# A change to a kernel

A Trainium2 kernel in Tile. Each change is traced through the code before it is run; then its result is given, and at the end why.

## The inputs

From the reference program:

~~~python
D_MODEL = 1024
BATCH = 1
SEQ = 512
DEPTH = 2
DEC_BATCH = 8
DEC_SEQ = 8
PAST_LEN = 4096
PAGE_SIZE = 128
N_MIXERS = 2
N_SSM_LAYERS = (DEPTH + 1) // 2
N_CONV_LAYERS = DEPTH // 2
GROUP_SIZE = 16
N_GROUPS = D_MODEL // GROUP_SIZE
P_STATE = 64
D_CONV = D_MODEL
CONV_W = 3
D_FF = 4 * D_MODEL
EPS = 1e-6
DT_MIN = 1e-3
DT_MAX = 1e-1
kernel_name = "s5_shortconv_macaron_decode_step"
~~~

The reference program's inputs, by name, type and shape:

~~~text
x_prompt: float32 [1, 512, 1024]
x_sample: float32 [8, 8, 1024]
state_ssm_re: float32 [1, 8, 64, 64]
state_ssm_im: float32 [1, 8, 64, 64]
cache_conv: float32 [1, 8, 2, 1024]
norm_g: float32 [2, 3, 1024]
final_norm_g: float32 [1024]
ffn_w_gate_up: float32 [2, 2, 1024, 8192]
ffn_w_down: float32 [2, 2, 4096, 1024]
ssm_lam_re: float32 [1, 64, 64]
ssm_lam_im: float32 [1, 64, 64]
ssm_log_dt: float32 [1, 64]
ssm_b_re: float32 [1, 64, 64, 16]
ssm_b_im: float32 [1, 64, 64, 16]
ssm_c_re: float32 [1, 64, 16, 64]
ssm_c_im: float32 [1, 64, 16, 64]
ssm_d: float32 [1, 1024]
ssm_w_glu: float32 [1, 1024, 2048]
conv_w_in: float32 [1, 1024, 3072]
conv_w: float32 [1, 3, 1024]
conv_w_out: float32 [1, 1024, 1024]
~~~

## The kernel

This version passes the check below. Parts that the changes do not touch are left out, as marked.

~~~python
from contextlib import ExitStack
import concourse.bass as bass
import concourse.tile as tile
from concourse import mybir
from concourse.masks import make_identity
from concourse._compat import with_exitstack
F32 = mybir.dt.float32
F32R = mybir.dt.float32r
I32 = mybir.dt.int32
AF = mybir.ActivationFunctionType
ALU = mybir.AluOpType
MUL, ADD, SUB = ALU.mult, ALU.add, ALU.subtract
P = 128
D = 1024
NT = 8
FF = 4096
TC = 8
NS = 8
NK = 64
W = NS + NK
N = TC * W
NH = N // 2
G = 64
NP = 64
PAIRS = 32
EPS = 1e-6
MAGIC = 12582912.0
@with_exitstack
def trunk_kernel(ctx: ExitStack, tc: tile.TileContext, a, o):
    nc = tc.nc
    V, S, T, GP, SP = nc.vector, nc.scalar, nc.tensor, nc.gpsimd, nc.sync
    const = ctx.enter_context(tc.tile_pool(name="const", bufs=1))
    actp = ctx.enter_context(tc.tile_pool(name="actp", bufs=18))
    rawp = ctx.enter_context(tc.tile_pool(name="rawp", bufs=3))
    wp = ctx.enter_context(tc.tile_pool(name="wp", bufs=3))
    tmp = ctx.enter_context(tc.tile_pool(name="tmp", bufs=6))
    stp = ctx.enter_context(tc.tile_pool(name="stp", bufs=1))
    psp = ctx.enter_context(tc.tile_pool(name="psp", bufs=4, space=bass.MemoryType.PSUM))
    dram = ctx.enter_context(tc.tile_pool(name="dram", bufs=1, space=bass.MemoryType.DRAM))
    ctx.enter_context(tc.manual_schedule())
    uid = [0]
    def nm(s):
        uid[0] += 1
        return f"{s}_{uid[0]}"
    def ctile(shape, dt, name):
        return const.tile(shape, dt, name=name, tag=name)
    def act(shape=(P, 2, N), dt=F32R, name="act"):
        return actp.tile(list(shape), dt, name=nm(name), tag="act")
    def tmpt(shape=(P, N), name="tmp"):
        return tmp.tile(list(shape), F32, name=nm(name), tag="tmp")
    def psum():
        return psp.tile([P, 2, 512], F32, name=nm("ps"), tag="ps")
    def h2(t):
        return t.rearrange("p (b n) -> p b n", b=2)
    def raw32(t):
        return t.bitcast(F32)
# ... lines 57 to 77 stand in the diff
    GF, GD, GW = 6, 7, 8
# ... lines 79 to 116 stand in the diff
        return u
    state = {}
    def square_in(i):
        if i == 0:
            state["acc"] = stp.tile([P, N], F32, name=nm("acc"), tag="acc")
            S.activation(state["acc"], x[:, i], AF.Square)
        else:
            t = tmpt(name="sq")
            S.activation(t, x[:, i], AF.Square)
            V.tensor_add(state["acc"], state["acc"], t)
    def scaled_in(i, g):
        t = act(name="xg")
        S.activation(t[:, 0], x[:, i], AF.Copy, scale=g)
# ... lines 130 to 143 stand in the diff
        S.activation(r, v, AF.Ln)
        S.activation(r, r, AF.Exp, scale=-0.5)
        n = tmpt(name="newt")
        V.tensor_mul(n, r, r)
        V.tensor_mul(n, n, v)
        V.tensor_scalar(n, n, -0.5, 1.5, op0=MUL, op1=ADD)
        rs = stp.tile([P, N], F32, name=nm("rstd"), tag="rstd")
        V.tensor_mul(rs, r, n)
        state["rstd"] = rs
    def ffn(l, f, after):
        wgu, wd = a["ffn_w_gate_up"][l, f], a["ffn_w_down"][l, f]
        hs, gates = {}, {}
# ... lines 156 to 158 left out
                V.tensor_mul(h2(t), ps[:, :, :NH], h2(state["rstd"]))
# ... lines 160 to 165 left out
                V.tensor_mul(h2(t), ps[:, :, :NH], h2(state["rstd"]))
# ... lines 167 to 178 left out
        def gu_pair(d):
            ug = unit(wgu[:, d * P:(d + 2) * P], 8, 2 * P)
            uu = unit(wgu[:, FF + d * P:FF + (d + 2) * P], 8, 2 * P)
            xs = lambda: state["xg"]
            out = []
# ... lines 184 to 191 stand in the diff
            for hf in range(2):
                u = unit(wd[c * 512:(c + 1) * 512, hf * 512:(hf + 1) * 512], 4, 512)
                for s in range(2):
# ... lines 195 to 201 stand in the diff
                steps.extend(down_steps(c - 1))
            steps.extend(gu_pair(4 * c + 2))
# ... lines 204 to 230 stand in the diff
    wt_d = dram.tile([NT, P, 1024], F32, name="wt_d")
    z_d = dram.tile([NT, P, 15, 16], F32, name="z_d")
    pw_d = dram.tile([2, TC, PAIRS, P], F32, name="pw_d")
    bb_d = dram.tile([2, 16, PAIRS, P], F32, name="bb_d")
    u_d = dram.tile([NT, P, N], F32, name="u_d")
    y_d = dram.tile([NT, 8, P, W], F32, name="y_d")
# ... lines 237 to 240 left out
    ts_ = V.tensor_scalar
    stt = V.scalar_tensor_tensor
    def exp_exact(out, z, t1, t2):
        ts_(t1, z, 88.0, -87.0, op0=ALU.min, op1=ALU.max)
        ts_(t2, t1, 1.4426950408889634, MAGIC, op0=MUL, op1=ADD)
# ... lines 246 to 248 left out
        ts_(exi, t2, 127.0, 8388608.0, op0=ADD, op1=MUL)
# ... lines 250 to 252 left out
        stt(out, out, 1.0, exi.bitcast(F32), op0=ADD, op1=MUL)
    def bg_load():
        rows = act([96, P], F32, "lamrows")
        GP.dma_start(rows[0:32], a["ssm_lam_re"][0].rearrange("(t g) p -> t (g p)", g=2))
        GP.dma_start(rows[32:64], a["ssm_lam_im"][0].rearrange("(t g) p -> t (g p)", g=2))
        dl = act([96, 2], F32, "ldt")
        GP.dma_start(dl[64:96], a["ssm_log_dt"][0].rearrange("(t g) -> t g", g=2))
# ... lines 260 to 273 stand in the diff
        state["lr"], state["li"] = par[:, 0], par[:, 1]
        V.tensor_copy(par, ps[:, 0, 0:96].rearrange("p (a t) -> p a t", a=3))
        state["dt"] = sm()
        state["t"] = [sm() for _ in range(6)]
        t = state["t"]
        exp_exact(state["dt"], par[:, 2], t[0], t[1])
    def bg_mag():
# ... lines 281 to 285 left out
    def bg_trig():
        th = state["th"]
        m, r, z, s, c, e = state["t"]
        ts_(m, th, 0.6366197723675814, MAGIC, op0=MUL, op1=ADD)
# ... lines 290 to 297 left out
        stt(s, s, 1.0, r, op0=ADD, op1=MUL)
# ... lines 299 to 302 left out
        ts_(c, c, 1.0, None, op0=ADD)
    def bg_quadrant():
        m, r, z, s, c, e = state["t"]
        ts_(z, m, 0.25, -0.375, op0=MUL, op1=ADD)
        ts_(z, z, MAGIC, None, op0=ADD)
# ... lines 308 to 310 left out
        ts_(q1, m, 1.0, None, op0=ALU.is_equal)
        ts_(ge2, m, 2.0, None, op0=ALU.is_ge)
        ts_(z, m, 2.0, None, op0=ALU.is_equal)
        ts_(od, m, 3.0, None, op0=ALU.is_equal)
# ... lines 315 to 336 left out
    def bg_powers():
# ... lines 338 to 349 left out
    def bg_fcoef():
# ... lines 351 to 372 left out
    def bg_unit_powers():
        er, ei, mg = state["c1"], state["s1"], state["mag"]
        t1, t2 = state["t"][0], state["t"][1]
        for _ in range(3):
# ... lines 377 to 405 left out
    def bg_bbar():
# ... lines 407 to 414 left out
    def bg_bb_out():
        bb = state["bb"]
        for q in range(2):
            ps = psum()
            for u in range(4):
                T.transpose(ps[:, 0, u * P:(u + 1) * P],
                            bb[:, q, u * 8:(u + 1) * 8].rearrange("p t c -> p (t c)"), ident)
            t = tmpt([P, 4, P], "bbT")
# ... lines 423 to 433 stand in the diff
                            rev[:, u * 4:(u + 1) * 4].rearrange("p j t -> p (j t)"), ident)
            t = tmpt([P, 2, P], "pwT")
            S.activation(t.rearrange("p u x -> p (u x)"), ps[:, 0, 0:256], AF.Copy)
            GP.dma_start(pw_d[q].rearrange("(u j) t x -> (j t) u x", u=2), t)
    def bg_ws_load(i):
        def go():
            pr = act([P, 2, 512], F32, "pri")
            br = act([P, 2, 512], F32, "bri")
            for q in range(2):
                s = pw_d[q, 0, 4 * i:4 * i + 4, :]
                GP.dma_start(pr[:, q], bass.AP(tensor=s.tensor, offset=s.offset,
                                               ap=[[0, 16], [PAIRS * P, TC], [1, 512]]))
                s = bb_d[q, 0, 4 * i:4 * i + 4, :]
                GP.dma_start(br[:, q], bass.AP(tensor=s.tensor, offset=s.offset,
                                               ap=[[PAIRS * P, 16], [0, TC], [1, 512]]))
            state["ws", i] = (pr, br)
        return go
    def bg_ws(i):
        def go():
            pr, br = state.pop(("ws", i))
            ws = act([P, 2, 512], F32, "ws")
            t1, t2 = tmpt(name="wst")[:, :512], tmpt(name="wst")[:, :512]
            cmul(ws[:, 0], ws[:, 1], pr[:, 0], pr[:, 1], br[:, 0], br[:, 1], t1, t2)
            GP.dma_start(ws_d[i], ws.rearrange("p a b -> p (a b)"))
        return go
    def bg_c_load():
        c_in = act([P, 2, 4, P], F32, "c_in")
        for q, s in enumerate(("ssm_c_re", "ssm_c_im")):
            v = a[s][0].rearrange("(u t g) c p -> u g t c p", u=4, g=2)
            for u in range(4):
                for g in range(2):
                    GP.dma_start(c_in[:, q, u, g * NP:(g + 1) * NP], v[u, g])
        state["c_in"] = c_in
# ... lines 467 to 473 stand in the diff
        state["cc"] = cc
        for q in range(2):
            ps = psum()
            for u in range(4):
                T.transpose(ps[:, 0, u * P:(u + 1) * P], state["c_in"][:, q, u], ident)
            S.activation(cc[:, q].rearrange("p t c -> p (t c)"), ps[:, 0, :], AF.Copy)
    def bg_q(i):
        def go():
            cc = state["cc"]
            sl = slice(4 * i, 4 * i + 4)
            q = act([P, 2, 4, 16, 9], F32, "q")
            state["q", i] = q
            sh = [P, 4, 16, 9]
            cr, ci = (cc[:, k, sl, :, None].to_broadcast(sh) for k in range(2))
            pr, pi = (t[:, sl, None, :].to_broadcast(sh) for t in (pwr, pwi))
            t1, t2 = (tmpt(name="qt").rearrange("p (t c n) -> p t c n", t=4, c=16) for _ in range(2))
            V.tensor_mul(t1, cr, pr)
            V.tensor_mul(t2, ci, pi)
            V.tensor_sub(q[:, 0], t1, t2)
            V.tensor_mul(t1, cr, pi)
            V.tensor_mul(t2, ci, pr)
            stt(q[:, 1], t1, -1.0, t2, op0=MUL, op1=SUB)
            bd, bb = bdiag[i % 2], state["bb"]
            for g in range(2):
                s = slice(g * NP, (g + 1) * NP)
                S.activation(bd[s, :, :, g], bb[s, :, sl], AF.Copy)
        return go
    def bg_lag(i):
        def go():
            q, bd = state["q", i], bdiag[i % 2]
            wy = act([P, 2, 4, 16, TC], F32, "wy")
            for k in range(2):
# ... lines 506 to 513 stand in the diff
                             start=k == 0, stop=k == 1)
            kk = tmpt([P, TC, 16], "lagk")
            stt(kk[:, 0], dmask, gcol(GD, i), ps[:, 0, 0:16], op0=MUL, op1=ADD)
            S.activation(kk[:, 1:], ps[:, 0, 16:P].rearrange("p (n c) -> p n c", c=16), AF.Copy)
            GP.dma_start(z_d[i, :, 7:15], kk)
        return go
    def bg_toep(i):
        def go():
            t = act([P, 8, TC, 16], F32, "toep")
            state["toep", i] = t
            zv = z_d[i].rearrange("(g c) l d -> c g l d", c=16)
            tv = t.rearrange("(c j) g n d -> j c g n d", j=TC)
            for j in range(TC):
                GP.dma_start(tv[j], zv[:, :, 7 - j:15 - j, :])
        return go
    def bg_toep_out(i):
        def go():
            t = state.pop(("toep", i))
            w = act([P, 8, 16, TC], F32, "toepp")
            S.activation(w, t.rearrange("p g n d -> p g d n"), AF.Copy)
            GP.dma_start(wt_d[i], w.rearrange("p g d n -> p (g d n)"))
        return go
    def bg_s0_load():
# ... lines 537 to 541 left out
    def bg_s0():
        ps = psum()
        for q in range(4):
            T.transpose(ps[:, 0, q * P:(q + 1) * P], state["s0in"][:, q], ident)
        for q in range(2):
            V.tensor_copy(s0[:, q], ps[:, 0, q * 256:(q + 1) * 256].rearrange("p (s t) -> p t s", t=PAIRS))
        b = [P, PAIRS, NS]
        ar, ai = (t[:, :, 8:9].to_broadcast(b) for t in (pwr, pwi))
# ... lines 550 to 602 stand in the diff
        c2 = cosT[:, None, sl].to_broadcast([P, 2, 4, NK])
        def t512(name):
            return tmpt(name=name)[:, :512].rearrange("p (q t k) -> p q t k", q=2, t=4)
        Sv = pv[:, :, :, NS:W]
        v, t2 = t512("v"), t512("t2")
# ... lines 608 to 617 stand in the diff
                                 v[:, q].rearrange("p t k -> p (t k)"), 0.0, op0=MUL, op1=ADD)
        V.tensor_mul(v, g, c2)
        V.tensor_mul(t2[:, 0], g[:, 1], s)
# ... lines 621 to 643 stand in the diff
    def ssm_split(i):
# ... lines 645 to 671 stand in the diff
            for u in range(2):
                T.transpose(ps[:, 0, (2 * q + u) * P:(2 * q + u + 1) * P],
                            ns[:, q, 4 * u:4 * u + 4].rearrange("p s t -> p (s t)"), ident)
        t = tmpt([P, 4, P], "nsout")
        S.activation(t.rearrange("p a b -> p (a b)"), ps[:, 0, :], AF.Copy)
        for q, n in enumerate(("new_re_s", "new_im_s")):
            GP.dma_start(o[n][0].rearrange("(u s) (t g) p -> (s t) u (g p)", u=2, g=2), t[:, 2 * q:2 * q + 2])
        ps = psum()
# ... lines 680 to 685 left out
    def glu():
# ... lines 687 to 700 left out
        xs = lambda: state["xg"]
        first = len(steps)
        for i in range(0, NT, 2):
            ua = unit(w[:, i * P:(i + 2) * P], 8, 2 * P)
            ub = unit(w[:, D + i * P:D + (i + 2) * P], 8, 2 * P)
# ... lines 706 to 723 stand in the diff
            S.activation(cache, ps[:, 0, 0:P].rearrange("p (i e) -> p i e", e=16), AF.Copy)
        def scaled(key):
            def go(ps):
                t = tmpt(name="cv")
                V.tensor_mul(h2(t), ps[:, :, :NH], h2(state["rstd"]))
                g[key] = t
            return go
# ... lines 731 to 737 stand in the diff
                S.activation(head[:, :, 0:NS], cache[:, i].rearrange("p (s w) -> p w s", w=2), AF.Copy)
                tail = zp[:, 8 * W:].rearrange("p (w k) -> p w k", w=2)
                S.activation(head[:, :, NS + 1:], tail[:, :, NS:W - 1], AF.Copy)
                zl = zlast[:, i].rearrange("p (w e) -> p w e", w=2)
                S.activation(zl[:, :, 0:NS], tail[:, :, 0:NS], AF.Copy)
                S.activation(zl[:, :, NS:], tail[:, :, W - 1:], AF.Copy)
# ... lines 744 to 765 left out
        def rows_out():
# ... lines 767 to 776 left out
        xs = lambda: state["xg"]
        first = len(steps)
        for i in range(0, NT, 2):
            uc = unit(w_in[:, D + i * P:D + (i + 2) * P], 8, 2 * P)
            uv = unit(w_in[:, 2 * D + i * P:2 * D + (i + 2) * P], 8, 2 * P)
            for s in range(2):
                steps.append(Step(uc, s, xs, [scaled(("c", i + s))]))
                steps.append(Step(uv, s, xs, [value(i + s)]))
# ... lines 785 to 880 stand in the diff
_OUTS = [("y_prompt", (1, 512, 1024)), ("y_sample", (8, 8, 1024)),
         ("new_re_p", (1, 1, 64, 64)), ("new_im_p", (1, 1, 64, 64)), ("new_conv_p", (1, 1, 2, 1024)),
         ("new_re_s", (1, 8, 64, 64)), ("new_im_s", (1, 8, 64, 64)), ("new_conv_s", (1, 8, 2, 1024))]
def kernel(**inputs):
# ... lines 885 to 901 left out
~~~

## The check

Each version is built for the chip and then run in the instruction-level simulator with its race detector on. The run must end, and the outputs must be finite and agree with the reference within bounds. A version can fail by a data race, a semaphore race, a deadlock, NaN or inf, wrong values, a read of memory that it has not written, or a refusal by the build. The simulator fills memory that was never written with NaN and refuses most reads of bytes that still belong to an earlier tile. Tile gives a tile its slot at its first write; tiles of one tag take their slots in the order in which the code first writes them, while other ready work may be reordered; a deadlock over slots is found when the kernel is built.

## Change 1, to the kernel above

~~~diff
--- before.py
+++ after.py
@@ -57,21 +57,14 @@
     x = ctile([P, NT, N], F32, "x")
     ident = ctile([P, P], F32, "ident")
     make_identity(nc, ident)
-    ones = ctile([P, P], F32R, "ones")
-    GP.memset(raw32(ones), 1.0)
-    xin = []
-    for j in range(TC):
-        t = act([W, D], F32, "xin")
-        q = (SP, S)[j % 2]
-        q.dma_start(t[:NS], a["x_sample"][:, j, :])
-        q.dma_start(t[NS:], a["x_prompt"][0].rearrange("(k j) d -> j k d", j=TC)[j])
-        xin.append(t)
+    ones = ctile([P, P], F32, "ones")
+    GP.memset(ones, 1.0)
     NV = 88
     prow = act([NV, P], F32, "prow")
-    GP.dma_start(prow[0:48], a["norm_g"].rearrange("l n (i p) -> (l n i) p", p=P))
-    GP.dma_start(prow[48:56], a["final_norm_g"].rearrange("(i p) -> i p", p=P))
-    GP.dma_start(prow[56:64], a["ssm_d"].rearrange("l (i p) -> (l i) p", p=P))
-    GP.dma_start(prow[64:88], a["conv_w"].rearrange("l w (i p) -> (l w i) p", p=P))
+    S.dma_start(prow[0:48], a["norm_g"].rearrange("l n (i p) -> (l n i) p", p=P))
+    S.dma_start(prow[48:56], a["final_norm_g"].rearrange("(i p) -> i p", p=P))
+    S.dma_start(prow[56:64], a["ssm_d"].rearrange("l (i p) -> (l i) p", p=P))
+    S.dma_start(prow[64:88], a["conv_w"].rearrange("l w (i p) -> (l w i) p", p=P))
     vecs = ctile([P, NV], F32, "vecs")
     def gcol(n, i):
         return vecs[:, n * 8 + i:n * 8 + i + 1]
@@ -79,38 +72,54 @@
     class Unit:
         def __init__(self, src, nk, w):
             self.src, self.nk, self.w, self.left = src, nk, w, w * nk // D
-        def load(self):
-            self.t = rawp.tile([P, 2048], F32, name=nm("raw"), tag="raw")
-            self.v = self.t[:, :self.nk * self.w].rearrange("p (k m) -> p k m", k=self.nk)
-            SP.dma_start(self.v, self.src.rearrange("(k p) m -> p k m", p=P))
+        def load(self, part=None):
+            if part in (None, 0):
+                self.t = rawp.tile([P, 2048], F32, name=nm("raw"), tag="raw")
+                self.v = self.t[:, :self.nk * self.w].rearrange("p (k m) -> p k m", k=self.nk)
+            h = D // self.nk
+            c = slice(0, self.w) if part is None else slice(part * h, part * h + h)
+            SP.dma_start(self.v[:, :, c], self.src.rearrange("(k p) m -> p k m", p=P)[:, :, c])
     class Step:
-        def __init__(self, unit, sub, rhs, evac, pre=None, post=None):
-            self.unit, self.sub, self.rhs, self.evac = unit, sub, rhs, evac
-            self.pre, self.post = pre, post
+        def __init__(self, unit, sub, rhs, evac, post=None):
+            self.unit, self.sub, self.rhs, self.evac, self.post = unit, sub, rhs, evac, post
             self.nk = unit.nk
             self.nm = 8 // unit.nk
-        def split(self):
+            self.ps = None
+            self.k_major = False
+        def split(self, pool=None):
             w = D // self.nk
             src = self.unit.v[:, :, self.sub * w:(self.sub + 1) * w]
-            self.wh = wp.tile([P, self.nk, w], F32R, name=nm("wh"), tag="wh")
-            self.wl = wp.tile([P, self.nk, w], F32R, name=nm("wl"), tag="wl")
+            if pool:
+                self.wh, self.wl = (pool((P, self.nk, w), F32R, n) for n in ("wh", "wl"))
+            else:
+                self.wh = wp.tile([P, self.nk, w], F32R, name=nm("wh"), tag="wh")
+                self.wl = wp.tile([P, self.nk, w], F32R, name=nm("wl"), tag="wl")
             S.activation(self.wh, src, AF.Copy)
             V.tensor_sub(self.wl, src, raw32(self.wh))
-        def matmuls(self):
-            self.ps = []
+        def mm(self, m, k, x, halves=(0, 1)):
+            if self.ps is None:
+                self.ps = [None] * self.nm
+            if self.ps[m] is None:
+                self.ps[m] = psum()
+            c = slice(m * P, (m + 1) * P)
+            for wt, part in ((self.wh, 0), (self.wh, 1), (self.wl, 0)):
+                for b in halves:
+                    T.matmul(self.ps[m][:, b, :NH], wt[:, k, c], x[:, part, b * NH:(b + 1) * NH],
+                             start=k == 0 and wt is self.wh and part == 0,
+                             stop=k == self.nk - 1 and wt is self.wl)
+        def matmuls(self, ks=None):
             xs = self.rhs()
-            for m in range(self.nm):
-                ps = psum()
-                self.ps.append(ps)
-                c = slice(m * P, (m + 1) * P)
-                for k in range(self.nk):
-                    first, last = k == 0, k == self.nk - 1
-                    for wt, part in ((self.wh, 0), (self.wh, 1), (self.wl, 0)):
-                        for b in range(2):
-                            T.matmul(ps[:, b, :NH], wt[:, k, c], xs[k][:, part, b * NH:(b + 1) * NH],
-                                     start=first and wt is self.wh and part == 0,
-                                     stop=last and wt is self.wl)
+            ks = range(self.nk) if ks is None else ks
+            if self.k_major:
+                for k in ks:
+                    for m in range(self.nm):
+                        self.mm(m, k, xs[k])
+            else:
+                for m in range(self.nm):
+                    for k in ks:
+                        self.mm(m, k, xs[k])
     units, steps = [], []
+    starts, pairs, glu_first = [], [], []
     def unit(src, nk, w):
         u = Unit(src, nk, w)
         units.append(u)
@@ -130,14 +139,9 @@
         V.scalar_tensor_tensor(t[:, 1], x[:, i], g, raw32(t[:, 0]), op0=MUL, op1=SUB)
         return t
     def rstd_of_acc():
-        hl = act(name="acchl")
-        S.activation(hl[:, 0], state["acc"], AF.Copy)
-        V.tensor_sub(hl[:, 1], state["acc"], raw32(hl[:, 0]))
         ps = psum()
         for b in range(2):
-            for part in range(2):
-                T.matmul(ps[:, b, :NH], ones, hl[:, part, b * NH:(b + 1) * NH],
-                         start=part == 0, stop=part == 1)
+            T.matmul(ps[:, b, :NH], ones, state["acc"][:, b * NH:(b + 1) * NH], start=True, stop=True)
         v = tmpt(name="var")
         V.tensor_scalar(h2(v), ps[:, :, :NH], 1.0 / D, EPS, op0=MUL, op1=ADD)
         r = tmpt(name="r0")
@@ -184,8 +188,6 @@
             for s in range(2):
                 out.append(Step(ug, s, xs, [gate(d + s)]))
                 out.append(Step(uu, s, xs, [up(d + s)]))
-            if d == 0:
-                out[0].post = rstd_of_acc
             return out
         def down_steps(c):
             out = []
@@ -195,7 +197,9 @@
                     i = hf * 4 + s * 2
                     out.append(Step(u, s, lambda: [hs[c * 4 + k] for k in range(4)],
                                     [down(c, i), down(c, i + 1)]))
+            out[0].k_major = True
             return out
+        starts.append(len(steps))
         for c in range(8):
             steps.extend(gu_pair(4 * c))
             if c:
@@ -204,27 +208,36 @@
         steps.extend(down_steps(7))
     def next_norm(n):
         def go(i):
-            square_in(i)
             if i == 0:
                 state["xg_next"] = []
             state["xg_next"].append(scaled_in(i, gcol(n, i)))
+            square_in(i)
             if i == NT - 1:
                 state["xg"] = state["xg_next"]
         return go
     bg = []
-    cosT = ctile([P, PAIRS, NK], F32, "cosT")
-    sinT = ctile([P, PAIRS, NK], F32, "sinT")
+    trig = ctile([P, 2, PAIRS * NK], F32, "trig")
+    cosT, sinT = (trig[:, q].rearrange("p (t k) -> p t k", k=NK) for q in range(2))
     mag8 = ctile([P, PAIRS], F32, "mag8")
     s0 = ctile([P, 2, PAIRS, NS], F32, "s0")
     ns = ctile([P, 2, NS, PAIRS], F32, "ns")
     hfin = ctile([P, 2, PAIRS], F32, "hfin")
-    small = ctile([P, 40, PAIRS], F32, "small")
-    pwr = ctile([P, PAIRS, 9], F32, "pwr")
-    pwi = ctile([P, PAIRS, 9], F32, "pwi")
-    bdiag = [ctile([P, 2, 4, 2, 16], F32, f"bdiag{i}") for i in range(2)]
+    scr = ctile([P, 2368], F32, "scr")
+    def cut(at, *dims):
+        n = 1
+        for d in dims:
+            n *= d
+        names = [f"a{k}" for k in range(len(dims))]
+        return scr[:, at:at + n].rearrange(f"p ({' '.join(names)}) -> p {' '.join(names)}",
+                                           **dict(zip(names, dims)))
+    small = cut(0, 40, PAIRS)
+    bdiag = [cut(1280 + 256 * k, 2, 4, 2, 16) for k in range(2)]
+    pwr, pwi = cut(1792, PAIRS, 9), cut(2080, PAIRS, 9)
+    Hb = [cut(584 * k, 2, 292) for k in range(2)]
+    magT = [cut(1168 + 256 * k, 4, NK) for k in range(2)]
     dmask = ctile([P, 16], F32, "dmask")
-    magT = [ctile([P, 4, NK], F32, f"magT{i}") for i in range(2)]
-    Hb = [ctile([P, 2, 320], F32, f"H{i}") for i in range(2)]
+    warm = ctile([P, 1], F32, "warm")
+    strip = ctile([P, P + TC], F32, "strip")
     exi = ctile([P, PAIRS], I32, "exi")
     ws_d = dram.tile([NT, P, 1024], F32, name="ws_d")
     wy_d = dram.tile([NT, P, 1024], F32, name="wy_d")
@@ -260,14 +273,13 @@
         state["rows"], state["dl"] = rows, dl
         for b in bdiag:
             GP.memset(b, 0.0)
-        for b in magT:
-            GP.memset(b, 0.0)
-        for b in Hb:
-            GP.memset(b, 0.0)
+        GP.memset(strip, 0.0)
+        GP.memset(strip.rearrange("p (a b) -> p a b", b=TC)[:, :, TC - 1:], 1.0)
+    def bg_rows():
+        S.activation(state["rows"][64:96].rearrange("t (g p) -> t g p", g=2),
+                     state["dl"][64:96, :, None].to_broadcast([32, 2, NP]), AF.Copy)
     def bg_params():
-        rows, dl = state["rows"], state["dl"]
-        S.activation(rows[64:96].rearrange("t (g p) -> t g p", g=2),
-                     dl[64:96, :, None].to_broadcast([32, 2, NP]), AF.Copy)
+        rows = state["rows"]
         ps = psum()
         T.transpose(ps[:, 0, 0:96], rows, ident[:96, :96])
         par = sm(3)
@@ -423,11 +435,14 @@
             S.activation(t.rearrange("p u x -> p (u x)"), ps[:, 0, :], AF.Copy)
             for u in range(4):
                 GP.dma_start(bb_d[q].rearrange("c t x -> t c x")[u * 8:(u + 1) * 8], t[:, u])
-    def bg_pw_out():
+    def bg_pw_rev():
         for q, pw in enumerate((pwr, pwi)):
-            rev = tmpt([P, TC, PAIRS], "rev")
+            rev = state["rev", q] = tmpt([P, TC, PAIRS], "rev")
             for j in range(TC):
                 S.activation(rev[:, j], pw[:, :, 7 - j], AF.Copy)
+    def bg_pw_out():
+        for q in range(2):
+            rev = state.pop(("rev", q))
             ps = psum()
             for u in range(2):
                 T.transpose(ps[:, 0, u * P:(u + 1) * P],
@@ -467,7 +482,7 @@
         zt = act([P, 112], F32, "zeros")
         GP.memset(zt, 0.0)
         for i in range(NT):
-            GP.dma_start(z_d[i].rearrange("p l c -> p (l c)")[:, 0:112], zt)
+            SP.dma_start(z_d[i].rearrange("p l c -> p (l c)")[:, 0:112], zt)
         V.tensor_reduce(dmask, ident.rearrange("p (b c) -> p c b", c=16), axis=mybir.AxisListType.X, op=ADD)
     def bg_c():
         cc = act([P, 2, PAIRS, 16], F32, "cT")
@@ -506,8 +521,8 @@
                 S.activation(wy[:, k], q[:, k, :, :, 1:9], AF.Copy)
             GP.dma_start(wy_d[i], wy.rearrange("p a t c j -> p (a t c j)"))
             ps = psum()
-            for t4 in range(4):
-                for k in range(2):
+            for k in range(2):
+                for t4 in range(4):
                     T.matmul(ps[32 * t4:32 * t4 + 32, 0, 0:P],
                              bd[:, k, t4].rearrange("p g c -> p (g c)"),
                              q[:, k, t4, :, 0:TC].rearrange("p c n -> p n c"),
@@ -550,53 +565,81 @@
         t1, t2 = (tmpt(name="s0t")[:, :256].rearrange("p (t s) -> p t s", s=NS) for _ in range(2))
         cmul(ns[:, 0].rearrange("p s t -> p t s"), ns[:, 1].rearrange("p s t -> p t s"),
              ar, ai, s0[:, 0], s0[:, 1], t1, t2)
-    bg += [bg_load, None, bg_params, bg_mag, bg_trig, bg_quadrant, bg_powers, bg_fcoef, bg_unit_powers,
-           bg_pw_out, bg_bbar, bg_bb_out]
+    def bg_clear():
+        for b in Hb + magT:
+            GP.memset(b, 0.0)
+    bg += [bg_load, None, None, bg_rows, bg_params, bg_mag, bg_trig, bg_quadrant, bg_powers, bg_fcoef, bg_pw_rev,
+           bg_unit_powers, bg_pw_out, bg_bbar, None, bg_bb_out]
     bg += [bg_table(lv, 0) for lv in range(1, 4)]
     for lv in (4, 5):
         bg += [bg_table(lv, 0), bg_table(lv, 1)]
-    bg += [bg_s0_load, None, bg_s0]
+    bg += [bg_s0_load, None, None, bg_s0]
     for i in range(NT):
         bg += [bg_ws_load(i), None, bg_ws(i)]
-    bg += [bg_c_load, None, bg_c]
+    bg += [bg_c_load, None, None, None, bg_c, bg_q(0)]
     for i in range(NT):
-        bg += [bg_q(i), bg_lag(i)]
+        if i < NT - 1:
+            bg += [bg_q(i + 1)]
+        bg += [bg_lag(i)]
         if i > 0:
             bg += [bg_toep(i - 1)]
         if i > 1:
             bg += [bg_toep_out(i - 2)]
-    bg += [bg_toep(7), bg_toep_out(6), None, bg_toep_out(7)]
+    bg += [bg_toep(7), bg_toep_out(6), None, bg_toep_out(7), bg_clear]
     ss = {}
-    def ssm_consts(i, names):
-        for n, src in (("ws", ws_d), ("wy", wy_d), ("wt", wt_d)):
-            if n in names:
-                t = act([P, 1024], F32, n)
-                SP.dma_start(t, src[i])
-                ss[n, i] = t
-    def ssm_in(i):
-        u = tmpt(name="u")
-        stt(u, x[:, i], gcol(1, i), state["rstd"], op0=MUL, op1=MUL)
-        SP.dma_start(u_d[i], u)
-        U = act([P, 600], F32, "U")
-        GP.memset(U[:, N:], 0.0)
+    def ssm_load(n, i):
+        if i < NT:
+            t = act([P, 1024], F32, n)
+            SP.dma_start(t, {"ws": ws_d, "wy": wy_d, "wt": wt_d}[n][i])
+            ss[n, i] = t
+    def ssm_bounce(i):
+        t = tmpt(name="xg1")
+        S.activation(t, x[:, i], AF.Copy, scale=gcol(1, i))
+        S.dma_start(u_d[i], t)
+        U = act([P, N], F32, "U")
         src = u_d[i]
-        SP.dma_start(U[:, :N].rearrange("p (g k) -> p g k", k=W),
+        SP.dma_start(U.rearrange("p (g k) -> p g k", k=W),
                      bass.AP(tensor=src.tensor, offset=src.offset, ap=[[W, P], [16 * N, 8], [1, W]]))
         ss["U", i] = U
+        square_in(i)
+    def chunk_rstd():
+        ps = psum()
+        for j in range(TC):
+            T.matmul(ps[:, 0, 0:W], strip[:, TC - 1 - j:TC - 1 - j + P], state["acc"][:, j * W:(j + 1) * W],
+                     start=j == 0, stop=j == TC - 1)
+        v, r, n, R = (tmpt(name=k)[:, 0:W] for k in ("cv", "cr", "cn", "R"))
+        ts_(v, ps[:, 0, 0:W], 1.0 / D, EPS, op0=MUL, op1=ADD)
+        inv_sqrt(R, v, r, n)
+        return R
+    def inv_sqrt(out, v, r, n):
+        S.activation(r, v, AF.Sqrt)
+        V.reciprocal(r, r)
+        V.tensor_mul(n, r, r)
+        V.tensor_mul(n, n, v)
+        ts_(n, n, -0.5, 1.5, op0=MUL, op1=ADD)
+        V.tensor_mul(out, r, n)
+    def sqrt_table():
+        S.activation(warm, ones[:, 0:1], AF.Sqrt)
+    def ssm_scale(eng, i, R):
+        if i < NT:
+            U = ss["U", i].rearrange("p (g k) -> p g k", k=W)
+            eng.tensor_mul(U, U, R[:, None, :].to_broadcast([P, 8, W]))
     def ssm_state(i):
         U, ws = ss["U", i], ss.pop(("ws", i)).rearrange("p (q m) -> p q m", q=2)
         ps = psum()
+        for t4 in range(4):
+            for q in range(2):
+                for g2 in range(2):
+                    g = 2 * t4 + g2
+                    T.matmul(ps[g2 * NP:(g2 + 1) * NP, q, t4 * P:t4 * P + W],
+                             ws[:, q, t4 * P + g2 * NP:t4 * P + (g2 + 1) * NP],
+                             U[:, g * W:(g + 1) * W], start=True, stop=True)
+        return ps
+    def ssm_scan(i, ps):
         pv = ps.rearrange("p q (t k) -> p q t k", t=4)
-        for t4 in range(4):
-            for g2 in range(2):
-                g = 2 * t4 + g2
-                for q in range(2):
-                    T.matmul(ps[g2 * NP:(g2 + 1) * NP, q, t4 * P:t4 * P + 96],
-                             ws[:, q, t4 * P + g2 * NP:t4 * P + (g2 + 1) * NP],
-                             U[:, g * W:g * W + 96], start=True, stop=True)
         sl = slice(4 * i, 4 * i + 4)
         H, mg = Hb[i % 2], magT[i % 2]
-        Hv = H[:, :, 0:292].rearrange("p q (t k) -> p q t k", k=73)
+        Hv = H.rearrange("p q (t k) -> p q t k", k=73)
         S.activation(mg[:, :, 1:], mag8[:, sl, None].to_broadcast([P, 4, NK - 1]), AF.Copy)
         S.activation(Hv[:, :, :, 0:NS], s0[:, :, sl], AF.Copy)
         c, s = cosT[:, sl], sinT[:, sl]
@@ -608,10 +651,10 @@
         V.tensor_mul(v, Sv, c2)
         V.tensor_mul(t2[:, 0], Sv[:, 1], s)
         V.tensor_mul(t2[:, 1], Sv[:, 0], s)
+        nv = ns[:, :, :, sl].rearrange("p q s t -> p q t s")
+        V.tensor_add(nv, nv, pv[:, :, :, 0:NS])
         V.tensor_add(v[:, 0], v[:, 0], t2[:, 0])
         V.tensor_sub(v[:, 1], v[:, 1], t2[:, 1])
-        nv = ns[:, :, :, sl].rearrange("p q s t -> p q t s")
-        V.tensor_add(nv, nv, pv[:, :, :, 0:NS])
         g = t512("g")
         for q in range(2):
             V.tensor_tensor_scan(g[:, q].rearrange("p t k -> p (t k)"), mg.rearrange("p t k -> p (t k)"),
@@ -621,23 +664,28 @@
         V.tensor_mul(t2[:, 1], g[:, 0], s)
         V.tensor_sub(Hv[:, 0, :, 9:73], v[:, 0], t2[:, 0])
         V.tensor_add(Hv[:, 1, :, 9:73], v[:, 1], t2[:, 1])
-        S.activation(hfin[:, :, sl], Hv[:, :, :, 72], AF.Copy)
+    def ssm_final(i):
+        Hv = Hb[i % 2].rearrange("p q (t k) -> p q t k", k=73)
+        S.activation(hfin[:, :, 4 * i:4 * i + 4], Hv[:, :, :, 72], AF.Copy)
     def ssm_out(i):
         U, wt = ss.pop(("U", i)), ss.pop(("wt", i))
         wy = ss.pop(("wy", i)).rearrange("p (q t m) -> p q t m", q=2, t=4)
         H = Hb[i % 2]
         ps = psum()
-        for g in range(8):
-            t4, g2 = g // 2, g % 2
-            s = slice(g2 * NP, (g2 + 1) * NP)
-            out = ps[:, g2, t4 * P:t4 * P + 96]
-            T.matmul(out, wt[:, g * P:(g + 1) * P], U[:, g * W:g * W + 96], start=True, stop=False)
+        for t4 in range(4):
+            out = [ps[:, g2, t4 * P:t4 * P + W] for g2 in range(2)]
+            for g2 in range(2):
+                g = 2 * t4 + g2
+                T.matmul(out[g2], wt[:, g * P:(g + 1) * P], U[:, g * W:(g + 1) * W], start=True, stop=False)
             for q in range(2):
-                T.matmul(out, wy[s, q, t4], H[s, q, t4 * 73:t4 * 73 + 96], start=False, stop=q == 1)
+                for g2 in range(2):
+                    s = slice(g2 * NP, (g2 + 1) * NP)
+                    T.matmul(out[g2], wy[s, q, t4], H[s, q, t4 * 73:t4 * 73 + W], start=False, stop=q == 1)
         yg = tmpt(name="yg")
         S.activation(yg.rearrange("p (t g k) -> p g t k", g=2, k=W),
                      ps.rearrange("p g (t k) -> p g t k", k=P)[:, :, :, 0:W], AF.Gelu_apprx_tanh)
-        SP.dma_start(y_d[i].rearrange("g p k -> p g k"), yg.rearrange("p (g k) -> p g k", k=W))
+        S.dma_start(y_d[i].rearrange("g p k -> p g k"), yg.rearrange("p (g k) -> p g k", k=W))
+    def ssm_back(i):
         yt = tmpt(name="yt")
         SP.dma_start(yt, y_d[i].rearrange("g (c j) k -> (g c) (j k)", j=TC))
         ss["yt", i] = yt
@@ -645,27 +693,48 @@
         yt = ss.pop(("yt", i))
         y = act(name="y")
         S.activation(y[:, 0], yt, AF.Copy)
-        V.tensor_sub(y[:, 1], yt, raw32(y[:, 0]))
+        GP.tensor_sub(y[:, 1], yt, raw32(y[:, 0]))
         ss["y", i] = y
     def ssm_prefetch():
-        for i in range(2):
-            ssm_consts(i, ("ws", "wy", "wt"))
-    def ssm():
-        rstd_of_acc()
-        for i in range(3):
-            ssm_in(i)
-        for i in range(NT + 2):
+        sqrt_table()
+        for n, i in (("ws", 0), ("ws", 1), ("wy", 0), ("wt", 0), ("wy", 1), ("wt", 1)):
+            ssm_load(n, i)
+    def ssm(n):
+        g = steps[n:n + 4]
+        R = chunk_rstd()
+        ssm_scale(V, 0, R)
+        ssm_scale(V, 1, R)
+        def products(ms, ks):
+            for k in ks:
+                for m in ms:
+                    g[m].mm(0, k, ss["y", k])
+        for i in range(NT + 1):
             if i < NT:
-                ssm_state(i)
-            if i + 3 < NT:
-                ssm_in(i + 3)
-            if 1 <= i <= NT:
+                ps = ssm_state(i)
+                ssm_load("ws", i + 2)
+            if i >= 2:
+                ssm_back(i - 2)
+            if i < NT:
+                ssm_scan(i, ps)
+                ssm_scale(GP, i + 2, R)
+            if i >= 1:
+                ssm_final(i - 1)
                 ssm_out(i - 1)
-            if i + 2 < NT:
-                ssm_consts(i + 2, ("ws", "wy", "wt"))
-            if i >= 2:
-                ssm_split(i - 2)
+                ssm_load("wy", i + 1)
+                ssm_load("wt", i + 1)
+            if i >= 3:
+                ssm_split(i - 3)
+                products((0, 1), (i - 3,))
+        ssm_back(7)
+        split_next(act)
+        products((2, 3), range(6))
+        ssm_split(6)
+        ssm_split(7)
+        products((0, 1), (6, 7))
+        products((2, 3), (6, 7))
         state["xg"] = [ss["y", i] for i in range(NT)]
+        for k in range(4):
+            finish(n + k, 5 if k < 3 else 4)
     def after_ssm_state_out():
         ps = psum()
         for q in range(2):
@@ -706,18 +775,20 @@
             for s in range(2):
                 steps.append(Step(ua, s, xs, [val(i + s)]))
                 steps.append(Step(ub, s, xs, [gate(i + s)]))
-        steps[first].pre = ssm
+        glu_first.append(first)
         steps[first + 2].post = after_ssm_state_out
     def conv():
         w_in, w_out = a["conv_w_in"][0], a["conv_w_out"][0]
         g, ps_t = {}, {}
-        cache = const.tile([P, NT, 16], F32, name="cacheT", tag="cacheT")
-        zlast = const.tile([P, NT, 18], F32, name="zlast", tag="zlast")
-        zps = [const.tile([P, 2 * W + N], F32, name=f"zp{i}", tag=f"zp{i}") for i in range(1)]
+        zp = trig[:, 0, 0:2 * W + N]
+        cache = trig[:, 1, 0:128].rearrange("p (i e) -> p i e", e=16)
+        zlast = trig[:, 1, 128:272].rearrange("p (i e) -> p i e", e=18)
         def load_cache():
-            GP.memset(zps[0], 0.0)
-            t = act([16, D], F32, "cache_in")
-            GP.dma_start(t, a["cache_conv"][0].rearrange("s w d -> (s w) d"))
+            GP.memset(zp, 0.0)
+            state["cache"] = act([16, D], F32, "cache_in")
+            GP.dma_start(state["cache"], a["cache_conv"][0].rearrange("s w d -> (s w) d"))
+        def turn_cache():
+            t = state.pop("cache")
             ps = psum()
             for i in range(NT):
                 T.transpose(ps[:, 0, i * 16:(i + 1) * 16], t[:, i * P:(i + 1) * P], ident[:16, :16])
@@ -731,7 +802,6 @@
         def value(i):
             def go(ps):
                 scaled(("v", i))(ps)
-                zp = zps[0]
                 z = zp[:, 2 * W:]
                 V.tensor_mul(z, g.pop(("c", i)), g.pop(("v", i)))
                 head = zp[:, 0:2 * W].rearrange("p (w k) -> p w k", w=2)
@@ -785,96 +855,200 @@
             ub = unit(w_in[:, i * P:(i + 2) * P], 8, 2 * P)
             for s in range(2):
                 steps.append(Step(ub, s, xs, [gateb(i + s)]))
-        def post0():
-            rstd_of_acc()
-            load_cache()
-        steps[first].post = post0
+        starts.append(first)
+        steps[first - 12].post = load_cache
+        steps[first - 8].post = turn_cache
         hs = lambda: [g["h", k] for k in range(NT)]
         mid = len(steps)
         for i in range(0, NT, 2):
             uo = unit(w_out[:, i * P:(i + 2) * P], 8, 2 * P)
             for s in range(2):
                 steps.append(Step(uo, s, hs, [out(i + s)]))
-        steps[mid].post = rows_out
-    def final():
-        rstd_of_acc()
-        ys = []
-        for i in range(NT):
-            t = tmpt(name="yf") if i < 0 else act([P, N], F32, "yf")
-            stt(t, x[:, i], gcol(GF, i), state["rstd"], op0=MUL, op1=MUL)
-            ys.append(t)
-        yp = o["y_prompt"][0].rearrange("(k j) d -> j k d", j=TC)
-        for j in range(TC):
+        pairs.append(mid)
+        steps[mid + 1].post = rows_out
+    def tail(n):
+        last = steps[n:n + 4]
+        split_next(act)
+        hs = last[0].rhs()
+        yp = o["y_prompt"][0].rearrange("(k j) d -> k j d", j=TC)
+        J = TC // 2
+        sqrt_table()
+        for b in range(2):
+            cols = slice(b * NH, (b + 1) * NH)
+            if b == 0:
+                y = trig[0:W].rearrange("p a (j d) -> p (a j) d", d=D)
+                y = [y[:, j] for j in range(J)]
+            else:
+                y = []
+                for k in range(2):
+                    t = rawp.tile([P, 2048], F32, name=nm("y"), tag="raw")
+                    y += [t[0:W, :D], t[0:W, D:]]
+            acc = act([P, NH], F32, "acc2")
+            yx = {}
+            def rows(i):
+                ps = psum()
+                t = yx.pop(i)
+                for j in range(J):
+                    T.transpose(ps[:W, 0, j * P:(j + 1) * P], t[:, j * W:(j + 1) * W], ident)
+                for k in range(2):
+                    src = ps[:W, 0, k * 256:(k + 1) * 256].rearrange("p (j d) -> p j d", j=2)
+                    first = y[2 * k]
+                    dst = bass.AP(tensor=first.tensor, offset=first.offset + i * P,
+                                  ap=[list(first.ap[0]), [D, 2], [1, P]])
+                    if k:
+                        S.activation(dst, src, AF.Copy)
+                    else:
+                        V.tensor_copy(dst, src)
+            for i in range(NT):
+                st, m = last[i // 2], i % 2
+                ps = psum()
+                for k in range(4):
+                    for wt, part in ((st.wh, 0), (st.wh, 1), (st.wl, 0)):
+                        T.matmul(ps[:, 0, :NH], wt[:, k, m * P:(m + 1) * P], hs[k][:, part, cols],
+                                 start=k == 0 and wt is st.wh and part == 0, stop=k == 3 and wt is st.wl)
+                stt(x[:, i, cols], ps[:, 0, :NH], 0.5, x[:, i, cols], op0=MUL, op1=ADD)
+                yx[i] = act([P, NH], F32, "yx")
+                S.activation(yx[i], x[:, i, cols], AF.Copy, scale=gcol(GF, i))
+                if i == 0:
+                    S.activation(acc, x[:, i, cols], AF.Square)
+                else:
+                    t = tmpt([P, NH], "sq")
+                    S.activation(t, x[:, i, cols], AF.Square)
+                    V.tensor_add(acc, acc, t)
+                if i:
+                    rows(i - 1)
+            rows(NT - 1)
             ps = psum()
-            for i in range(NT):
-                T.transpose(ps[:W, i // 4, (i % 4) * P:(i % 4 + 1) * P], ys[i][:, j * W:(j + 1) * W], ident)
-            t = act([W, D], F32, "yrow")
-            if j % 2:
-                S.activation(t, ps[:W].rearrange("p b n -> p (b n)"), AF.Copy)
-            else:
-                V.tensor_copy(t, ps[:W].rearrange("p b n -> p (b n)"))
-            SP.dma_start(o["y_sample"][:, j, :], t[:NS])
-            SP.dma_start(yp[j], t[NS:])
-    ffn(0, 0, square_in)
+            for j in range(J):
+                T.matmul(ps[:W, 0, j:j + 1], acc[:, j * W:(j + 1) * W], ones[:, 0:1], start=True, stop=True)
+            v, r, t, rs = (tmpt([W, J], k) for k in ("tv", "tr", "tn", "ts"))
+            ts_(v, ps[:W, 0, 0:J], 1.0 / D, EPS, op0=MUL, op1=ADD)
+            inv_sqrt(rs, v, r, t)
+            for j in range(J):
+                if j % 2:
+                    S.activation(y[j], y[j], AF.Copy, scale=rs[:, j:j + 1])
+                else:
+                    ts_(y[j], y[j], rs[:, j:j + 1], None, op0=MUL)
+                SP.dma_start(yp[:, b * J + j], y[j][NS:W])
+                S.dma_start(o["y_sample"][:, b * J + j], y[j][0:NS])
+    ffn(0, 0, ssm_bounce)
     last_ffn1 = len(steps)
     glu()
     ffn(0, 1, next_norm(3))
     ffn(1, 0, next_norm(4))
     conv()
-    ffn(1, 1, square_in)
-    steps[last_ffn1 - 1].post = ssm_prefetch
-    LA = 2
+    ffn(1, 1, lambda i: None)
+    steps[last_ffn1 - 5].post = ssm_prefetch
     loaded, done = [0], [0]
     def load_next():
         if loaded[0] < len(units):
             units[loaded[0]].load()
             loaded[0] += 1
-    def split_next():
+    def split_next(pool=None):
         if done[0] < len(steps):
             st = steps[done[0]]
-            st.split()
+            st.split(pool)
             st.unit.left -= 1
             if st.unit.left == 0:
                 load_next()
             done[0] += 1
-    for _ in range(3):
-        load_next()
-    ps = psum()
-    T.transpose(ps[:, 0, 0:NV], prow, ident[:NV, :NV])
-    V.tensor_copy(vecs, ps[:, 0, 0:NV])
-    for j in range(TC):
-        ps = psum()
-        for i in range(NT):
-            T.transpose(ps[:, i // 4, (i % 4) * P:(i % 4) * P + W], xin[j][:, i * P:(i + 1) * P], ident[:W, :W])
-        pv = ps.rearrange("p b (i k) -> p b i k", k=P)[:, :, :, 0:W]
-        xv = x.rearrange("p (b i) n -> p b i n", b=2)[:, :, :, j * W:(j + 1) * W]
-        if j % 2:
-            S.activation(xv, pv, AF.Copy)
-        else:
-            V.tensor_copy(xv, pv)
-    split_next()
-    for i in range(NT):
-        next_norm(0)(i)
-    split_next()
-    for n, st in enumerate(steps):
-        split_next()
-        if st.pre:
-            st.pre()
-        st.matmuls()
+    def finish(n, ahead=4):
+        st = steps[n]
+        for ps, e in zip(st.ps, st.evac):
+            e(ps)
         if n >= 4 and bg:
             f = bg.pop(0)
             if f:
                 f()
-        if n == last_ffn1 - 1:
-            assert not bg, len(bg)
-        if st.post and st.post in (rstd_of_acc,) or (st.post and getattr(st.post, "__name__", "") == "post0"):
-            st.post()
-            st.post = None
-        for ps, e in zip(st.ps, st.evac):
-            e(ps)
+        while done[0] < min(n + ahead, len(steps) - 1):
+            split_next()
         if st.post:
             st.post()
-    final()
+    def pair(n, between=None):
+        st = steps[n:n + 2]
+        xs = st[0].rhs()
+        for k in range(NT):
+            if between:
+                between(k)
+            for t in st:
+                t.mm(0, k, xs[k])
+    def start(n, between=None):
+        pair(n, between)
+        if between:
+            split_next()
+        steps[n + 2].matmuls(range(4))
+        rstd_of_acc()
+        finish(n)
+        finish(n + 1)
+        steps[n + 2].matmuls(range(4, 8))
+        finish(n + 2)
+    xin = []
+    def load_x(i):
+        t = act([W, TC, P], F32, "xin")
+        SP.dma_start(t[NS:], a["x_prompt"][0].rearrange("(k j) d -> k j d", j=TC)[:, :, i * P:(i + 1) * P])
+        GP.dma_start(t[:NS], a["x_sample"][:, :, i * P:(i + 1) * P])
+        xin.append(t)
+    load_x(0)
+    units[0].load(0)
+    load_x(1)
+    units[1].load(0)
+    for i in range(2, NT):
+        load_x(i)
+    units[0].load(1)
+    units[1].load(1)
+    loaded[0] = 2
+    load_next()
+    ps = psum()
+    T.transpose(ps[:, 0, 0:NV], prow, ident[:NV, :NV])
+    V.tensor_copy(vecs, ps[:, 0, 0:NV])
+    state["xg"] = [act(name="xg") for _ in range(NT)]
+    state["acc"] = stp.tile([P, N], F32, name=nm("acc"), tag="acc")
+    turned = {}
+    def turn(i):
+        ps = turned[i] = psum()
+        for j in range(TC):
+            T.transpose(ps[:, j // 4, (j % 4) * W:(j % 4 + 1) * W], xin[i][:, j], ident[:W, :W])
+    def take(k):
+        if k == 0:
+            turn(0)
+        if k + 1 < NT:
+            turn(k + 1)
+        ps = turned.pop(k)[:, :, :NH]
+        t = state["xg"][k]
+        g = gcol(0, k)
+        S.activation(h2(t[:, 0]), ps, AF.Copy, scale=g)
+        stt(h2(t[:, 1]), ps, g, h2(raw32(t[:, 0])), op0=MUL, op1=SUB)
+        V.tensor_copy(h2(x[:, k]), ps)
+        if k == 0:
+            S.activation(h2(state["acc"]), ps, AF.Square)
+        else:
+            sq = tmpt(name="sq")
+            S.activation(h2(sq), ps, AF.Square)
+            GP.tensor_add(state["acc"], state["acc"], sq)
+    split_next()
+    split_next()
+    n = 0
+    while n < len(steps) - 4:
+        if n == 0:
+            start(0, take)
+            n += 3
+        elif n in starts:
+            start(n)
+            n += 3
+        elif n in glu_first:
+            ssm(n)
+            n += 4
+        elif n in pairs:
+            pair(n)
+            finish(n)
+            finish(n + 1)
+            n += 2
+        else:
+            steps[n].matmuls()
+            finish(n)
+            n += 1
+        assert not bg or n < last_ffn1, len(bg)
+    tail(n)
 _INS = ["x_prompt", "x_sample", "state_ssm_re", "state_ssm_im", "cache_conv", "norm_g", "final_norm_g",
         "ffn_w_gate_up", "ffn_w_down", "ssm_lam_re", "ssm_lam_im", "ssm_log_dt", "ssm_b_re", "ssm_b_im",
         "ssm_c_re", "ssm_c_im", "ssm_d", "ssm_w_glu", "conv_w_in", "conv_w", "conv_w_out"]
~~~

### Trace

1. The hunks, in order:
   - `ones` becomes F32. The early `xin` block goes, and `prow` loads move to S.
   - `Unit.load(part)` is added, `Step.split(pool)` can use tag "act", and `mm`/`matmuls(ks)` keep a PSUM tile per `m`.
   - `rstd_of_acc` becomes plain fp32. The `gu_pair` post goes, and `k_major` and `starts` are added.
   - `cosT`/`sinT` become views of `trig`. `small`, `bdiag`, `pwr`, `pwi`, `Hb` and `magT` become cuts of `scr`. `strip` and `warm` are new.
   - `bg` is split and reordered, and the `bg_lag` loops swap.
   - SSM: un-normalised bounce, `chunk_rstd`, scaling of U, and GLU products inside the loop.
   - Conv buffers move into `trig`. `final` becomes `tail`, and the main loop is rewritten.

2. fp32 sum. `ones` is set by `GP.memset(ones, 1.0)`, and both operands are F32. NH is 288 columns, below the 512 fp32 of a bank. `ps[:, b]` puts each half in its own bank. Closed.

3. `scr` overlays. `small` is 0..1279, `bdiag` 1280..1791, `pwr` 1792..2079 and `pwi` 2080..2367. `Hb` is 0..1167 and `magT` 1168..1679. Is `small` or `bdiag` read after `bg_clear`? The last `bdiag` reader is `bg_lag(7)`, and `bg_clear` is the last entry. `magT` stops at 1679, so `pwr` survives. H column 8 and `mg` column 0 keep zero from the memset. Columns 0..7, 9..72 of H and 1.. of mg are written before use. `H[s, q, t4*73 : +72]` ends inside 292. Closed.

4. Does `bg` finish in time? The entries are 16 + 7 + 4 + 24 + 6 + 28 + 5 = 90. The first FFN has 64 + 32 = 96 steps, and n = 4..95 gives 92 places. Entry b runs at n = b + 4, so the last runs at 93. The prefetch is `steps[91].post`, after entry 87. It reads blocks 0 and 1 only, written long before. `toep_out(7)` runs at 92, before `ssm_load("wt", 7)`. The assert holds.

5. wp slots (3 of each tag). `finish(n)` splits up to n+3, so live steps are n+1..n+3. In `ssm`, n..n+2 are in wp and n+3 goes to "act". `finish(n,5)` splits n+4 into n's slot, then n+5 and n+6, and the fourth call splits nothing. At the tail L-4..L-2 are in wp and L-1 in "act". Closed.

6. PSUM: 4 tiles of 2 banks. `start(0, take)` has two turned tiles and two accumulators, which makes 4; turn(2) follows the reads of turn 0. In `ssm`, g0 and g1 stay while state and output take two, again 4. `products((2, 3), range(6))` starts after the last output tile is read. In `start(n)` the live tiles are n, n+1, n+2 and the sum, 4. Closed.

7. has_written. `bg_lag` now interleaves four groups at partitions 32*t4. The Trainium skill's PSUM page says `first_mm` clears one bank and only the written quadrants, so the groups stay independent. In `ssm_out`, out[0] and out[1] are in different banks, and each t4 finishes before the next starts. Closed.

8. "act" in SSM (18). Six prefetched, four hs and eight U make 18, the last U after the last down matmuls have been issued. Inside `ssm` the count starts at 14, and after i=1 it is 13; i=3 ends at 12 with y0, and i=8 ends at 6. `split_next(act)` and y6, y7 bring 10. Fits.

9. "act" in the bg phase. xg takes 8, and hs reaches 6 at offsets 3..6 of a 12-step chunk. Entry 67, `bg_lag(3)`, runs at n = 71, offset 3, with hs already evacuated. cc, q3, q4, toep 1 and wy make 5: 8 + 6 + 5 = 19 against 18. Is that a cycle? wy's writer waits. Steps 72 to 75 of `down_steps` need no act tile; their splits use wp slots freed by earlier matmuls, and their matmuls release four hs. The check allows ready work to be reordered over a waiting first write. Strict order on S would block the split of step 74 behind wy, making a cycle. What `manual_schedule` enforces is not printed, so this stays the open risk.

10. tmp (6). At an SSM middle trip, R, yt(i-3), yt(i-2), v, t2 and g make 6. yg comes after the scan has released three. `rev` holds two across `unit_powers`, where the printed code adds few others. Fits.

11. Algebra. `strip` has ones at columns 7, 15, and so on. The slice from 7-j has column m set when m % 8 == j. U's partition is (c j) by stride W, so R matches. U0 and U1 are scaled on V before trip 0. U(i+2) is scaled on GP in trip i, before its state matmul. Closed.

12. Input. xin is [72, 8, 128], both DMA parts cover all 72 partitions, and the transposes give [128, 72] at (j%4)*72 in bank j//4. prow, eight xin and eight xg make 17 act tiles. Unit 0 and 1 column halves are both loaded before the splits of sub 1. GP touches only SBUF in `GP.tensor_add`. Closed.

13. Tail. `trig` as four rows of 1024 covers exactly 4096 columns; `zlast` was read at `rows_out`. The second half uses two raw tiles. `dst` spans [D,2],[1,P], adjacent rows in both cases. Transposes fill 4*128 = 512 columns. Every row byte is written over i = 0..7 before scaling. The [72,4] sums write each column once. `zp` needs 720 of 2048 columns and is cleared after the last use of cosT. Closed.

14. Weighing. The data paths, overlays, flags and counts close. The riskiest access is wy's first write at n = 71, which needs a nineteenth slot. It is relieved by the down steps' release of four hs if those may run ahead, and deadlocks if order is strict. The forecast is a pass, with a build deadlock as the main alternative.

Verdict before the run: it passes the check (chance of passing: 62 in 100).

### Result

The version deadlocked.

~~~text
DeadlockException: Deadlock detected!
Tile raw_503_5029 (needed by I-5030, InstDMACopy from kernel.py::81) is waiting for a slot of tag 'raw' of pool 'rawp' (bufs=3); all of that tag's slots are held by raw_461_4618, raw_483_4831, raw_489_4898.
Tile toepp_493_4955 (needed by I-4956, InstActivation from kernel.py::548) is waiting for a slot of tag 'act' of pool 'actp' (bufs=18); all of that tag's slots are held by bbar_148_1520, cT_419_4250, h_408_4130, h_418_4247, h_464_4672, h_477_4807, h_492_4952, q_470_4740, toep_465_4675, toep_486_4885, xg_14_147, xg_15_148, xg_16_149, xg_17_150, xg_18_151, xg_19_152, xg_20_153, xg_21_154.
If the tiles on a line above must be live at the same time, raise bufs= for their tag or give some of them another tag.
  line 1072, in kernel: with _tile.TileContext(nc) as tc:
~~~

## Trying a fix

Tag "act" is short. The first `toepp`, of `bg_toep_out(0)` (entry 65, n = 69), finds 18 slots held: eight xg, `bbar`, `cT`, one `q`, two `toep` and five `h`. Step 9 left out `bbar`, which `bg_q` reads through `state["bb"]`. The `toepp` copy blocks S, ahead of the splits that steps 73 to 75 need; only step 75's matmuls release four `h`. The raw line follows from the stalled splits. `bg_q(i + 1)` before `bg_lag(i)`, with the new entry positions, set it off. Recounted, entry 67 needs 20 slots, entries 68 and 77 need 19. A repair must supply two slots; removing the lookahead saves only one. The overlays cut `const` from about 61,500 to 50,900 bytes per partition; two slots of 4,608 fit.

~~~diff
--- before.py
+++ after.py
@@ -31,5 +31,5 @@
     V, S, T, GP, SP = nc.vector, nc.scalar, nc.tensor, nc.gpsimd, nc.sync
     const = ctx.enter_context(tc.tile_pool(name="const", bufs=1))
-    actp = ctx.enter_context(tc.tile_pool(name="actp", bufs=18))
+    actp = ctx.enter_context(tc.tile_pool(name="actp", bufs=20))
     rawp = ctx.enter_context(tc.tile_pool(name="rawp", bufs=3))
     wp = ctx.enter_context(tc.tile_pool(name="wp", bufs=3))
~~~

With 20 slots, n = 69 and 81 need 19, n = 71 and 73 need 20, and n = 72 and 74 need 19, so no first write waits on a later release. The pool grows by 9,216 bytes per partition, below the roughly 10,500 that `const` gave back, so the space total stays under that of the passing kernel. The remaining risk is a second fault in the rewritten SSM, conv or tail code, whose values have not yet been run. Chance of passing: 76 in 100.

The patched version passed the check.

The run confirms the one-line patch, which was not run on a chip. It cures the fault and gives up nothing of the change, only 9,216 bytes per partition; n = 71 and 73 fill all 20 slots. "A repair must supply two slots" is too strong: reordering entries could lower the demand instead (untested). "the splits that steps 73 to 75 need" omits step 72: `finish(68)` splits only through 71.

## Why change 1 failed

The rule that decides comes from the check's text and the message: a tile gets its slot at its first write, in code order. That S does not pass the blocked copy is inferred from `tc.manual_schedule()` and the message. The lines that create the `h` and `bbar` tiles are left out. The message shows these tiles held at the first `toepp`; the counts at the other steps take their lifetimes from the printed uses and from the step order. Before the change, no `q` was built ahead, and the background piece ran before its step's evacuations, so that step's `h` was not yet live.

On a chip. The build stops while the instructions are being ordered, so no program exists and nothing reaches a chip.

The trace in hindsight. Step 9 had the mechanism and a sum of 19 against 18, then left it open, and step 14 forecast a pass. With `bbar` the sum at n = 71 is 20, so the "nineteenth slot" of step 14 is false too. It supposed that steps 72 to 75 might run ahead of the waiting write. `finish` settles the program order: `f()` stands before `split_next()`, and the split begins with `S.activation(self.wh, src, AF.Copy)`, on the engine that the waiting write blocks, under `tc.manual_schedule()`.

It also took the wrong point: it looked at `bg_lag(3)`, while `bg_toep_out(0)` is met two steps earlier. An earlier excess went unseen as well: `bg_lag(0)` at n = 62 makes 19 (8 `xg`, 6 `h`, the tiles of `bbar` and `cT`, two `q` and `wy`). The message shows no jam there, because the split of step 63, whose matmuls complete the release of four `h` tiles, is already issued in `finish(60)`. The patched version has room for this one too.

The section on the fix names the lookahead and the entry positions, but not the move of the piece behind the evacuations. The splits did not move against the piece: in both versions those up to step n + 2 are issued before the piece of step n. The trace never compared them. Step 4's count of 90 entries is right, but it only shows that the list ends in time.

To carry over. When a change reorders or moves work that shares a tag, count live tiles at each first write, those carried in `state` included. If the sum exceeds `bufs`, check whether the releasing work, or anything that it needs, stands behind the waiting write on an engine that keeps program order. Here the releasing matmuls are on T, but the splits that they need are on S.
